# Tail of the hybrid block: loading the two branch outputs for the branch projections (SP loads, high/low split on ACT and DVE, load semaphores)

A Trainium2 kernel in raw Bass, reviewed for correctness before it was run.

## The reference

~~~python
import math
import jax, jax.numpy as jnp
from jax import lax
import numpy as np
D_MODEL = 1024
BATCH = 1
SEQ = 1024
DEPTH = 1
CHUNK = 64
EPS = 1e-6
SSM_HEADS = 16
SSM_HEAD_DIM = 64
SSM_D_INNER = SSM_HEADS * SSM_HEAD_DIM
SSM_GROUPS = 2
SSM_STATE = 128
SSM_CONV = 4
SSM_XBC = SSM_D_INNER + 2 * SSM_GROUPS * SSM_STATE
GDN_HEADS = 8
GDN_DK = 128
GDN_DV = 128
GDN_KEY = GDN_HEADS * GDN_DK
GDN_VAL = GDN_HEADS * GDN_DV
GDN_CONV = 4
GDN_QKV = 2 * GDN_KEY + GDN_VAL
D_FF = 4 * D_MODEL
FFN_CONV = 3
PLE_DIM = 256
IN_SIZES = (SSM_D_INNER, SSM_XBC, SSM_HEADS, GDN_QKV, GDN_VAL, GDN_HEADS, GDN_HEADS, 2 * D_MODEL)
IN_SPLITS = tuple(sum(IN_SIZES[:j + 1]) for j in range(len(IN_SIZES) - 1))
D_IN = sum(IN_SIZES)
kernel_name = 'hybrid_ssd_deltanet_parallel_gated_block'
def rms_norm(x, g):
    xf = x.astype(jnp.float32)
    y = xf * lax.rsqrt(jnp.mean(xf * xf, axis=-1, keepdims=True) + EPS)
    return (y * g.astype(jnp.float32)).astype(x.dtype)
def causal_dwconv(x, w):
    k, c = w.shape
    return lax.conv_general_dilated(
        x, w[:, None, :].astype(x.dtype), window_strides=(1,), padding=[(k - 1, 0)],
        dimension_numbers=('NWC', 'WIO', 'NWC'), feature_group_count=c)
def l2_normalize(x):
    return x * lax.rsqrt(jnp.sum(x * x, axis=-1, keepdims=True) + EPS)
def ssd_chunked(xh, dt, a, bm, cm):
    bsz, s, h, pd = xh.shape
    g, n = bm.shape[2], bm.shape[3]
    r = h // g
    c = s // CHUNK
    xc = (xh * dt[..., None]).reshape(bsz, c, CHUNK, g, r, pd)
    a_dt = jnp.moveaxis((dt * a).reshape(bsz, c, CHUNK, g, r), 2, -1)
    a_cum = jnp.cumsum(a_dt, axis=-1)
    bc = bm.reshape(bsz, c, CHUNK, g, n)
    cc = cm.reshape(bsz, c, CHUNK, g, n)
    causal = jnp.tril(jnp.ones((CHUNK, CHUNK), dtype=bool))
    seg = a_cum[..., :, None] - a_cum[..., None, :]
    lmat = jnp.exp(jnp.where(causal, seg, -jnp.inf))
    scores = jnp.einsum('bclgn,bcsgn->bcgls', cc, bc)
    y_diag = jnp.einsum('bcgrls,bcsgrp->bclgrp', scores[:, :, :, None] * lmat, xc)
    decay_states = jnp.exp(a_cum[..., -1:] - a_cum)
    states = jnp.einsum('bclgn,bcgrl,bclgrp->bcgrpn', bc, decay_states, xc)
    chunk_decay = jnp.exp(a_cum[..., -1])
    def step(carry, inp):
        st, dec = inp
        return carry * dec[..., None, None] + st, carry
    init = jnp.zeros((bsz, g, r, pd, n), jnp.float32)
    _, prev = lax.scan(step, init, (jnp.moveaxis(states, 1, 0), jnp.moveaxis(chunk_decay, 1, 0)))
    prev = jnp.moveaxis(prev, 0, 1)
    y_off = jnp.einsum('bclgn,bcgrpn,bcgrl->bclgrp', cc, prev, jnp.exp(a_cum))
    return (y_diag + y_off).reshape(bsz, s, h, pd)
def mamba2_branch(z, xbc, dt_raw, conv_w, conv_b, dt_bias, a_log, d_skip, norm_g):
    dtype = z.dtype
    xbc = jax.nn.silu(causal_dwconv(xbc, conv_w) + conv_b)
    xs, bm, cm = jnp.split(xbc, [SSM_D_INNER, SSM_D_INNER + SSM_GROUPS * SSM_STATE], axis=-1)
    bsz, s, _ = xs.shape
    f32 = jnp.float32
    xh = xs.reshape(bsz, s, SSM_HEADS, SSM_HEAD_DIM).astype(f32)
    dt = jax.nn.softplus(dt_raw.astype(f32) + dt_bias.astype(f32))
    a = -jnp.exp(a_log.astype(f32))
    y = ssd_chunked(xh, dt, a,
                    bm.reshape(bsz, s, SSM_GROUPS, SSM_STATE).astype(f32),
                    cm.reshape(bsz, s, SSM_GROUPS, SSM_STATE).astype(f32))
    y = y + d_skip.astype(f32)[:, None] * xh
    y = y.reshape(bsz, s, SSM_D_INNER) * jax.nn.silu(z.astype(f32))
    yg = y.reshape(bsz, s, SSM_GROUPS, SSM_D_INNER // SSM_GROUPS)
    yg = yg * lax.rsqrt(jnp.mean(yg * yg, axis=-1, keepdims=True) + EPS)
    return (yg.reshape(bsz, s, SSM_D_INNER) * norm_g.astype(f32)).astype(dtype)
def gated_delta_chunked(q, k, v, g, beta):
    bsz, s, h, dk = q.shape
    dv = v.shape[-1]
    c = s // CHUNK
    def chunks(t):
        return jnp.moveaxis(t.reshape((bsz, c, CHUNK) + t.shape[2:]), 3, 2)
    q = chunks(q) * (dk ** -0.5)
    k = chunks(k)
    v = chunks(v)
    g = chunks(g)
    beta = chunks(beta)
    gc = jnp.cumsum(g, axis=-1)
    lower = jnp.tril(jnp.ones((CHUNK, CHUNK), dtype=bool))
    strict = jnp.tril(jnp.ones((CHUNK, CHUNK), jnp.float32), -1)
    decay = jnp.exp(jnp.where(lower, gc[..., :, None] - gc[..., None, :], -jnp.inf))
    kb = k * beta[..., None]
    a_mat = jnp.einsum('bchid,bchjd->bchij', kb, k) * decay * strict
    t_mat = a_mat + jnp.eye(CHUNK, dtype=jnp.float32)
    rhs = jnp.concatenate([v * beta[..., None], kb * jnp.exp(gc)[..., None]], axis=-1)
    sol = lax.linalg.triangular_solve(t_mat, rhs, left_side=True, lower=True, unit_diagonal=True)
    u, w = jnp.split(sol, [dv], axis=-1)
    qk = jnp.einsum('bchid,bchjd->bchij', q, k) * decay
    q_dec = q * jnp.exp(gc)[..., None]
    k_dec = k * jnp.exp(gc[..., -1:] - gc)[..., None]
    last = jnp.exp(gc[..., -1])
    def step(state, inp):
        u_c, w_c, qk_c, qd_c, kd_c, last_c = inp
        v_new = u_c - jnp.einsum('bhld,bhdv->bhlv', w_c, state)
        o = jnp.einsum('bhld,bhdv->bhlv', qd_c, state) + jnp.einsum('bhij,bhjv->bhiv', qk_c, v_new)
        state = state * last_c[..., None, None] + jnp.einsum('bhld,bhlv->bhdv', kd_c, v_new)
        return state, o
    xs = tuple(jnp.moveaxis(t, 1, 0) for t in (u, w, qk, q_dec, k_dec, last))
    _, o = lax.scan(step, jnp.zeros((bsz, h, dk, dv), jnp.float32), xs)
    return jnp.transpose(o, (1, 0, 3, 2, 4)).reshape(bsz, s, h, dv)
def gdn_branch(qkv, gate, b_raw, a_raw, conv_w, dt_bias, a_log, norm_g):
    dtype = qkv.dtype
    f32 = jnp.float32
    qkv = jax.nn.silu(causal_dwconv(qkv, conv_w)).astype(f32)
    q, k, v = jnp.split(qkv, [GDN_KEY, 2 * GDN_KEY], axis=-1)
    bsz, s, _ = q.shape
    q = l2_normalize(q.reshape(bsz, s, GDN_HEADS, GDN_DK))
    k = l2_normalize(k.reshape(bsz, s, GDN_HEADS, GDN_DK))
    v = v.reshape(bsz, s, GDN_HEADS, GDN_DV)
    beta = jax.nn.sigmoid(b_raw.astype(f32))
    g = -jnp.exp(a_log.astype(f32)) * jax.nn.softplus(a_raw.astype(f32) + dt_bias.astype(f32))
    o = gated_delta_chunked(q, k, v, g, beta)
    o = o * lax.rsqrt(jnp.mean(o * o, axis=-1, keepdims=True) + EPS) * norm_g.astype(f32)
    o = o.reshape(bsz, s, GDN_VAL) * jax.nn.silu(gate.astype(f32))
    return o.astype(dtype)
def setup_inputs(seed: int = 0) -> dict:
    key = jax.random.key(seed)
    ks = iter(jax.random.split(key, 48))
    f32 = jnp.float32
    def nrm(shape, scale):
        return jax.random.normal(next(ks), shape, f32) * scale
    def gain(n):
        return 1.0 + nrm((DEPTH, n), 0.02)
    def dt_bias(n):
        u = jax.random.uniform(next(ks), (DEPTH, n), f32)
        dt = jnp.exp(u * (math.log(0.1) - math.log(1e-3)) + math.log(1e-3))
        return dt + jnp.log(-jnp.expm1(-dt))
    def a_log(n):
        return jnp.log(jax.random.uniform(next(ks), (DEPTH, n), f32, 1.0, 16.0))
    return {
        'x': nrm((BATCH, SEQ, D_MODEL), 1.0),
        'p': nrm((DEPTH, BATCH, SEQ, PLE_DIM), 1.0),
        'g_mix_pre': gain(D_MODEL),
        'w_in': nrm((DEPTH, D_MODEL, D_IN), D_MODEL ** -0.5),
        'conv_ssm_w': nrm((DEPTH, SSM_CONV, SSM_XBC), SSM_CONV ** -0.5),
        'conv_ssm_b': nrm((DEPTH, SSM_XBC), 0.02),
        'ssm_dt_bias': dt_bias(SSM_HEADS),
        'ssm_a_log': a_log(SSM_HEADS),
        'ssm_d': 1.0 + nrm((DEPTH, SSM_HEADS), 0.02),
        'ssm_norm_g': gain(SSM_D_INNER),
        'conv_gdn_w': nrm((DEPTH, GDN_CONV, GDN_QKV), GDN_CONV ** -0.5),
        'gdn_dt_bias': dt_bias(GDN_HEADS),
        'gdn_a_log': a_log(GDN_HEADS),
        'gdn_norm_g': gain(GDN_DV),
        'w_br_ssm': nrm((DEPTH, SSM_D_INNER, D_MODEL), SSM_D_INNER ** -0.5),
        'w_br_gdn': nrm((DEPTH, GDN_VAL, D_MODEL), GDN_VAL ** -0.5),
        'w_out': nrm((DEPTH, D_MODEL, D_MODEL), D_MODEL ** -0.5),
        'g_mix_post': gain(D_MODEL),
        'g_ffn_pre': gain(D_MODEL),
        'w_ffn_gate': nrm((DEPTH, D_MODEL, D_FF), D_MODEL ** -0.5),
        'w_ffn_up': nrm((DEPTH, D_MODEL, D_FF), D_MODEL ** -0.5),
        'conv_ffn_w': nrm((DEPTH, FFN_CONV, D_FF), FFN_CONV ** -0.5),
        'conv_ffn_b': nrm((DEPTH, D_FF), 0.02),
        'w_ffn_down': nrm((DEPTH, D_FF, D_MODEL), D_FF ** -0.5),
        'g_ffn_post': gain(D_MODEL),
        'w_ple_gate': nrm((DEPTH, D_MODEL, D_MODEL), D_MODEL ** -0.5),
        'w_ple_proj': nrm((DEPTH, PLE_DIM, D_MODEL), PLE_DIM ** -0.5),
        'g_ple_post': gain(D_MODEL),
    }
def reference(x, p, g_mix_pre, w_in, conv_ssm_w, conv_ssm_b, ssm_dt_bias, ssm_a_log, ssm_d, ssm_norm_g,
              conv_gdn_w, gdn_dt_bias, gdn_a_log, gdn_norm_g, w_br_ssm, w_br_gdn, w_out, g_mix_post,
              g_ffn_pre, w_ffn_gate, w_ffn_up, conv_ffn_w, conv_ffn_b, w_ffn_down, g_ffn_post,
              w_ple_gate, w_ple_proj, g_ple_post):
    for i in range(DEPTH):
        h = rms_norm(x, g_mix_pre[i])
        proj = h @ w_in[i]
        z, xbc, dt_raw, qkv, gate, b_raw, a_raw, m_gate = jnp.split(proj, IN_SPLITS, axis=-1)
        y_ssm = mamba2_branch(z, xbc, dt_raw, conv_ssm_w[i], conv_ssm_b[i], ssm_dt_bias[i],
                              ssm_a_log[i], ssm_d[i], ssm_norm_g[i])
        y_gdn = gdn_branch(qkv, gate, b_raw, a_raw, conv_gdn_w[i], gdn_dt_bias[i], gdn_a_log[i],
                           gdn_norm_g[i])
        gate_ssm, gate_gdn = jnp.split(jax.nn.sigmoid(m_gate), 2, axis=-1)
        mixed = gate_ssm * (y_ssm @ w_br_ssm[i]) + gate_gdn * (y_gdn @ w_br_gdn[i])
        x = x + rms_norm(mixed @ w_out[i], g_mix_post[i])
        h = rms_norm(x, g_ffn_pre[i])
        act = jax.nn.gelu(causal_dwconv(h @ w_ffn_gate[i], conv_ffn_w[i]) + conv_ffn_b[i], approximate=True)
        f = (act * (h @ w_ffn_up[i])) @ w_ffn_down[i]
        x = x + rms_norm(f, g_ffn_post[i])
        e = jax.nn.sigmoid(x @ w_ple_gate[i]) * (p[i].astype(x.dtype) @ w_ple_proj[i])
        x = x + rms_norm(e, g_ple_post[i])
    return x
_drawn_inputs = setup_inputs
def setup_inputs(seed=0):
    import zlib
    import numpy as np
    out = dict(_drawn_inputs(seed))
    spreads = {}
    factors = {'conv_ssm_b': 2.932,
     'ssm_d': 30.17,
     'ssm_norm_g': 14.146,
     'gdn_norm_g': 23.2,
     'g_mix_post': 3.819,
     'g_ffn_pre': 3.847,
     'conv_ffn_b': 5.469,
     'g_ffn_post': 19.242,
     'g_ple_post': 28.633}
    for name, (base, spread) in spreads.items():
        noise = np.random.default_rng([zlib.crc32(name.encode()), seed]).standard_normal(out[name].shape)
        drawn = base * np.exp(spread * noise) if base else spread * noise
        out[name] = __import__('jax').numpy.asarray(drawn.astype(out[name].dtype))
    for name, factor in factors.items():
        out[name] = (out[name] * factor).astype(out[name].dtype)
    return out
~~~

## The kernel before

This version passed the check below.

Parts that the change does not touch are left out, as marked.

~~~python
import numpy as np
import concourse.bass as bass
from concourse import mybir
from concourse.alu_op_type import AluOpType as ALU
from contextlib import ExitStack
D_MODEL, SEQ = 1024, 1024
P = 128
KD = D_MODEL // P
NCH = SEQ // P
SSM_HEADS, SSM_HEAD_DIM, SSM_GROUPS = 16, 64, 2
HPG = SSM_HEADS // SSM_GROUPS
GDN_HEADS, GDN_DK = 8, 128
PLE_DIM = 256
D_FF = 4096
EPS = 1e-6
XBC_T, QKV_T, Z_T, GATE_T, MG_T = 12, 24, 8, 8, 16
COL_Z, COL_XBC, COL_DT = 0, 1024, 2560
COL_QKV = COL_DT + SSM_HEADS
COL_GATE = COL_QKV + 3072
COL_B = COL_GATE + 1024
COL_A = COL_B + GDN_HEADS
COL_MG = COL_A + GDN_HEADS
ROW_DT, ROW_A, ROW_B, ROW_U = 0, 32, 64, 96
J_XS, J_BC, J_Q, J_K, J_V, J_Z, J_GATE, J_MG = 0, 8, 12, 20, 28, 36, 44, 52
N_SPILL = 68
FFN_GROUPS = D_FF // (2 * P)
NBUF = 4
BIG = 1.0e30
TM_DT, TM_CUM, TM_EXP, TM_BETA, TM_WD, TM_LAST, N_TM = range(7)
def hybrid_block_kernel(nc, x, p, g_mix_pre, w_in, conv_ssm_w, conv_ssm_b, ssm_dt_bias, ssm_a_log, ssm_d, ssm_norm_g,
# ... lines 31 to 34 left out
    ACT = mybir.ActivationFunctionType
    ds = bass.ds
    def scratch(name, shape):
        return nc.dram_tensor(name, shape, f32).ap()
# ... lines 39 to 49 left out
    def sb(name, shape, dt=f32, c=None):
        return (c or ctx).enter_context(nc.sbuf_tensor(name, shape, dt))
    def sem(name):
        return ctx.enter_context(nc.semaphore(name))
# ... lines 54 to 62 left out
    PR = {}
# ... lines 64 to 70 left out
    par_f = par[:, :, :].rearrange("p a b -> p (a b)")
    def pcol(name, i=0):
        return par_f[:, PR[name] + i:PR[name] + i + 1]
    def pcol_at(name, i, it, per):
        return par_f[:, ds(it * per + (PR[name] + i), 1)]
    ps = ctx.enter_context(nc.psum_tensor("ps", [P, 8, 512], f32))
# ... lines 77 to 168 left out
    CUM_A, BETA_U, WD_A, DT_D, CUM_D, EXP_D, EXP_A, EXP_U, WD_D, LAST_D, LAST_A = 0, 8, 16, 24, 40, 56, 72, 80, 88, 104, 120
    TM_COLS = [(CUM_A, TM_CUM, ROW_A, 8), (BETA_U, TM_BETA, ROW_U, 8), (WD_A, TM_WD, ROW_A, 8), (DT_D, TM_DT, ROW_DT, 16),
# ... lines 171 to 249 left out
    N_CONST, N_PARAM_DMA = 15, 12
    def branch_weights(which, n):
        return weights_k((w_br_ssm, w_br_gdn)[which])[:, :, n * 256:(n + 1) * 256]
    y_in, mg_in, res_in, res4_in, out_kept = (
# ... lines 254 to 261 left out
    U_SMALL, U_PROJ = 0, 1
    O_XT = [0, 1, 2, 3, 18, 19, 22, 23]
    O_H = [4, 5, 6, 7, 10, 11, 14, 15]
    O_SMALL, O_XBC0 = 8, 9
    O_P, O_PAR = [26, 27], 30
    O_XBC = 33
    H_SLOTS = [(0, 0), (0, 1), (1, 0), (1, 1)]
    UNUSED = {0: 6, 1: 6, 3: 1}
    O_QKV = O_XBC + XBC_T
    O_TM = O_QKV + 16
    O_QKV1 = O_TM + 2
    O_CUM = O_QKV1 + 4
    O_QKV2 = O_CUM + 3
    O_A = O_QKV2 + 4
    MG_PLAIN = 3
    MG_MIX = MG_T - MG_PLAIN
    O_MG = O_A + 32
    O_MIX = O_MG + MG_PLAIN
    O_BRS = O_MIX + NBUF * MG_MIX
    U_BRS = 1 + N_SPILL
    U_A, U_MG, U_MIX = 1 + J_Z, 1 + J_MG, 1 + J_MG + MG_PLAIN
    def xbc_use(o0, n):
        return O_XBC0 if (o0, n) == (O_XBC, 0) else o0 + n
    PROJ = [("ssm", COL_XBC, 4, J_XS, O_XBC), ("ssm", COL_XBC + 4 * P, XBC_T - 4, J_XS + 4, O_XBC + 4),
            ("gdn", COL_QKV, 16, J_Q, O_QKV), ("gdn", COL_QKV + 16 * P, 4, J_V, O_QKV1),
            ("gdn", COL_QKV + 20 * P, 4, J_V + 4, O_QKV2)]
    A_BUF = O_A % NBUF
# ... lines 289 to 329 left out
    def split_unit(pool, u0, n, it=None, per=0, k=KD):
# ... lines 331 to 348 left out
        waits_met(pool, pool_met)
        nc.gpsimd.tensor_scalar(hi, raw, 1.0, 0.0, ALU.mult, ALU.add).then_inc(split_done, 1)
        pool.wait_ge(split_done, 2 * u + 1 if it is None else it * (2 * per) + (2 * u + 1))
        nc.gpsimd.tensor_tensor(lo, raw, hi.bitcast(f32), ALU.subtract).then_inc(split_done, 1)
    def pe_steps(pe, u, b, ks, mov, lo_from=None, begin=True):
        slot = u % 2
        for k in ks:
            if lo_from is not None:
                pe.wait_ge(lo_done, lo_from + k + 1)
            wh, wl = (w[:, slot, k * P:(k + 1) * P] for w in (w_hi, w_lo))
            for half in range(2):
# ... lines 360 to 394 left out
    HEAD_SP, HEAD_L, TM_SRC, TM_END = 14, 15, 2, 3
# ... lines 396 to 443 left out
    HA = GDN_HEADS // 2
# ... lines 445 to 450 left out
    GIVEN = {
        "sp": (a_in, a_dn[0], a_dn[1], a_dq[0], a_dq[1], in_xbc, in_qk, in_bv, in_kd, in_mq, in_dec, in_z, in_g, in_nt, in_d),
        "pool": (a_seg, seg_done, xd_ready, xcd_ready, s_ssm_dec, s_gdn_dec),
        "pe": (a_sum, a_gram, a_vt, a_kt, r_done, h_done, xt_done, sc_done, ks_done, qs_done, off_done, vn_done, ds_done, o_done,
               diag_done, st_done, yt_done, yssq_done, ot_done),
        "act": (a_sq, a_rs, a_exp, kept_qk, kept_bk, kept_d[0], kept_d[1], kept_n[0], kept_n[1],
                r_copied, bs_copied, dec_exp, vn_copied, osq_done, ysq_done, orst_done, yrs_done, ys_kept, yg_kept),
        "dve": (a_qk, a_bv, a_gd, a_kd, x_scaled, m_ready, x_step, r_step, qs_scaled, y_sum, s_gdn_new, o_sum, s_ssm_new, o_ssq,
                y_mid, o_normed, y_out, yg_out),
# ... lines 460 to 480 left out
    def sp_mixer(sp):
# ... lines 482 to 511 left out
        def load_g(c):
            inverse_kept(sp)
            after(sp, yg_kept, c * 16)
            sp.dma_start(gt[:, :, :], spill_c[:, J_GATE:J_GATE + GATE_T, tokens(c)]).then_inc(in_g, 16)
        def load_inv(c):
# ... lines 517 to 616 left out
    def pe_mixer(pe):
        t = nc.tensor
        PA, PB, PC = 2, 4, 6
# ... lines 620 to 664 left out
        def main(c, more):
# ... lines 666 to 732 left out
            for h in range(GDN_HEADS):
                last = t.transpose(bank(PC, 2)[:, h * P:(h + 1) * P], qs[:, h, :], ident[:, :])
            last.then_inc(ot_done, 1)
            gemm(steps[6])
        ready_to_mix(pe)
# ... lines 738 to 757 left out
    def act_mixer(act):
        a = nc.scalar.activation
        PA, PB, PC = 2, 4, 6
# ... lines 761 to 768 left out
        def copy_r(c):
            for batch in range(2):
                after(act, r_done, c * 2 + batch + 1)
                after(act, h_done, c * 6)
                a(flat(rinv[:, heads_of(batch), :]), bank(PB + batch), ACT.Copy).then_inc(r_copied, 1)
        def copy_bs(c):
            after(act, sc_done, c + 1)
            after(act, st_done, c)
            after(act, m_ready, c * 2)
            a(flat(bs[:, :, :]), bank(PA), ACT.Copy).then_inc(bs_copied, 1)
        def exp_dec(c):
            after(act, seg_done, c * 2 + 2)
            a(dec[:, :, :], dec[:, :, :], ACT.Exp).then_inc(dec_exp, 1)
        def main(c, more):
            for batch in range(2):
                after(act, vn_done, c * 2 + (batch + 1))
                a(flat(rhs[:, heads_of(batch), :]), bank(PA + batch), ACT.Copy).then_inc(vn_copied, 1)
            if c in (1, 3):
                mg_evict({1: 3, 3: 6}[c])
# ... lines 788 to 799 left out
            after(act, o_normed, c)
            a(orst[:, :], orst[:, :], ACT.Ln, scale=1.0 / P, bias=eps_t[:, 0:1]).then_inc(orst_done, 1)
            after(act, yssq_done, c + 1)
            f = flat(yrs)
            a(f, bank(PC)[:, 0:2 * P], ACT.Ln, scale=1.0 / 512, bias=eps_t[:, 0:1]).then_inc(yrs_done, 1)
            after(act, orst_done, c * 2 + 1)
            a(orst[:, :], orst[:, :], ACT.Exp, scale=-0.5).then_inc(orst_done, 1)
            after(act, yrs_done, c * 2 + 1)
            a(f, f, ACT.Exp, scale=-0.5).then_inc(yrs_done, 1)
            if more:
                exp_dec(c + 1)
# ... lines 811 to 814 left out
            after(act, yg_out, c + 1)
            act.dma_start(y_c[:, KD:2 * KD, tokens(c)], gt[:, :, :]).then_inc(yg_kept, 16)
            if c in (1, 3, 4, 5, 6):
                mg_evict({1: 4, 3: 7, 4: 8, 5: 9, 6: 10}[c])
# ... lines 819 to 839 left out
    def dve_mixer(dve):
        v = nc.vector
        PA, PB, PC = 2, 4, 6
# ... lines 843 to 869 left out
        def main(c, more):
# ... lines 871 to 879 left out
            for batch in range(2):
                h = heads_of(batch)
                after(dve, qs_done, c * 2 + (batch + 1))
                after(dve, ot_done, c)
                v.tensor_tensor(qs[:, h, :], hd(bank(PB + batch), HA), wide(head_cols(c, EXP_A + h.start, HA), P),
                                ALU.mult).then_inc(qs_scaled, 1)
# ... lines 886 to 925 left out
            v.tensor_tensor(for_g, for_g, rs_g, ALU.mult).then_inc(y_out, 1)
            after(dve, ot_done, c + 1)
            after(dve, in_g, c * 16 + 16)
            v.scalar_tensor_tensor(out=gt[:, :, :], in0=bank(PC, 2).rearrange("p (h d) -> p h d", h=8), scalar=pcol("gdn_norm_g"),
                                   in1=gt[:, :, :], op0=ALU.mult, op1=ALU.mult).then_inc(yg_out, 1)
            if more:
# ... lines 932 to 939 left out
    A_START = [15, 27, 40, 55, 70, 85, 100, 116]
    A_AT = [(s, s + 3 + (c > 0), s + 8 + (c > 0), s + 11 + (c > 0)) for c, s in enumerate(A_START)]
# ... lines 942 to 994 left out
    def act_a(act):
# ... lines 996 to 1010 left out
        def norms(c):
# ... lines 1012 to 1014 left out
            for k, at in enumerate((8, 0)):
                after(act, a_rs, 4 * c + k + 1)
                a(flat(sqn_a[:, at:at + 8, :]), flat(sqn_a[:, at:at + 8, :]), ACT.Exp, scale=-0.5).then_inc(a_rs, 1)
        def decays(c, nth):
            i, at = c % 2, (8, 0)[nth]
# ... lines 1020 to 1157 left out
    SUB_STEPS = 63
# ... lines 1159 to 1188 left out
    HALF = SEQ // 2
    U_BRG, U_WO, U_F0 = U_BRS + 8, U_BRS + 16, U_BRS + 32
    U_F1 = U_F0 + 6
    Q_BRS = 1 + N_SPILL // 2
    Q_F0 = Q_BRS + 16
    Q_F1 = Q_F0 + 3
    O_BRG, O_WO = O_BRS + 8, O_BRS + 16
    O_WO_PAIR = [[O_WO + i for i in (0, 1, 2, 3)], [O_WO + i for i in (4, 6, 7, 9)]]
# ... lines 1197 to 1199 left out
    FFN_ITERS = (FFN_GROUPS - 2) // 2
    GU_U, DN_U, GU_Q, DN_Q, GU_O, DN_O = 4, 2, 2, 1, 4, 8
    U_LOOP, Q_LOOP, O_LOOP = U_F1 + GU_U + DN_U, Q_F1 + GU_Q + DN_Q, O_F1 + GU_O + DN_O
    PU, PQ, PO = 2 * (GU_U + DN_U), 2 * (GU_Q + DN_Q), 2 * (GU_O + DN_O)
    U_LAST, Q_LAST, O_LAST = U_LOOP + FFN_ITERS * PU, Q_LOOP + FFN_ITERS * PQ, O_LOOP + FFN_ITERS * PO
    O_LAST_PAIR = [[O_LAST + i for i in (0, 1, 2, 3)], [O_LAST + i for i in (4, 5, 7, 8)]]
    U_PP, Q_PP, O_PP = U_LAST + DN_U, Q_LAST + DN_Q, O_LAST + 9
    O_PP_TILE = [O_PP + i for i in (0, 1, 3, 4, 5, 6, 7, 8)]
    O_N3 = [O_LAST + 6, O_PP + 2]
    U_PG, Q_PG, O_PG = U_PP + 2, Q_PP + 1, O_PP + 9
    O_PG_PAIR = [[O_PG + i for i in (0, 1, 2, 3)], [O_PG + i for i in (4, 6, 7, 12)]]
    O_N4 = O_PG + 5
    O_OUT = [O_PG + i for i in (8, 9, 10, 11)]
    O_ET = [O_PG + 14 + i for i in range(4)]
    O_X2T = [O_PG + 18 + i for i in range(4)]
    O_NONE = O_PG + 13
# ... lines 1216 to 1223 left out
    SQUARES = [("n1", 0, 0), ("n1", 0, 1), ("n1", 0, 2), ("n1", 0, 3), ("n1", 1, 0), ("n1", 1, 1),
               ("n2", 0, 0), ("n2", 0, 1), ("n2", 0, 2), ("n2", 0, 3), ("n1", 1, 2), ("n1", 1, 3),
               ("n2", 1, 0), ("n2", 1, 1), ("n2", 1, 2), ("n2", 1, 3)] + \
        [("n3", h, m) for h in range(2) for m in range(4)] + [("n4", 0, m) for m in range(4)]
    ADDED = [s for s in SQUARES if s[2]]
    RS_COUNT = {("n1", 0): 1, ("n2", 0): 2, ("n1", 1): 3, ("n2", 1): 4, ("n3", 0): 5, ("n3", 1): 6, ("n4", 0): 7}
    X1_STEP = {"A0": 3, "A1": 5, "A2": 7, "A3": 8}
    STEP = {"S0": 1, "S1": 2, "S2": 3, "S3": 4, "A0": 5, "S4": 6, "S5": 7, "A1": 8, "S6": 9, "S7": 10, "A2": 11, "A3": 12}
    def acc_of(name, h):
        return {"n1": mg3, "n2": acc3, "n3": fa, "n4": fa}[name][:, h, :]
    def squares_of(name):
        return sq3 if name in ("n1", "n2") else ring3
    def rs_of(name, h):
        return (rs3 if name in ("n1", "n2") else rs4)[:, in_half(h)]
    def e_rows(t):
        return e_all[:, 2 * t:2 * t + 2, 0:HALF]
    def adds_before(name, h):
        return ADDED.index((name, h, 3)) + 1
    def ffn_steps(eng, first, gate_up, down):
        first()
        gate_up(None, 1, U_F1, Q_F1, O_F1)
        down(None, 0, U_F1 + GU_U, Q_F1 + GU_Q, O_F1 + GU_O)
        with eng.Fori(0, FFN_ITERS) as it:
            for i in range(2):
                u, q, o = U_LOOP + i * PU // 2, Q_LOOP + i * PQ // 2, O_LOOP + i * PO // 2
                gate_up(it, 2 + i, u, q, o)
                down(it, 1 + i, u + GU_U, q + GU_Q, o + GU_O)
    wo_blocks = [weights_k(w_out)[:, :, n * 256:(n + 1) * 256] for n in range(4)]
    branch_blocks = [branch_weights(w, n) for w in range(2) for n in range(4)] + wo_blocks + wo_blocks
    w_gate_k, w_up_k, w_pg_k = weights_k(w_ffn_gate), weights_k(w_ffn_up), weights_k(w_ple_gate)
    w_down_k = w_ffn_down.rearrange("l (g k q) n -> g q (l k) n", k=2, q=P)
    w_pp_k = weights_k(w_ple_proj)
    L_Y, L_MIX, L_FFN, L_X2 = KD, 3 * KD, 4 * KD, 5 * KD
    def sp_tail(sp):
        blocks = [2]
        def next_block():
            if blocks[0] < len(branch_blocks):
                load_block(sp, branch_blocks[blocks[0]], Q_BRS, blocks[0])
                blocks[0] += 1
        after(sp, ys_kept, 16 * NCH)
        for i in range(2 * KD):
            if i == KD:
                after(sp, yg_kept, 16 * NCH)
            if i >= 2:
                sp.wait_ge(lo_done, L_Y + i - 1)
            sp.dma_start(ring3[:, i % 2, :], y_cm[i]).then_inc(y_in[i % 2], 16)
            if i == KD - 1:
                next_block()
        sp.wait_ge(spilled[0], uses_spilled(J_MG + MG_PLAIN, 0) + 16 * MG_MIX)
        for i in range(MG_T):
            if i % 2 == 0 and i:
                next_block()
            if i >= 2:
                sp.wait_ge(gated, i - 1)
            else:
                sp.wait_ge(lo_done, L_Y + 2 * KD)
            sp.dma_start(ring3[:, i % 2, :], spill[J_MG + i]).then_inc(mg_in[i % 2], 16)
        b, c = uses(O_WO - 1, 0)
        sp.wait_ge(tile_done[b], c + 1)
        sp.wait_ge(xt_kept, 48)
        sp.dma_start(res3[:, :, :], x_cm.rearrange("k q t -> q k t")).then_inc(res_in[0], 16)
        while blocks[0] < len(branch_blocks):
            next_block()
        def first_load():
            for n in range(3):
                load_block(sp, (w_up_k, w_gate_k)[n % 2][:, :, 0:256], Q_F0, n)
        def gu_load(it, g, u, q, o):
            for i, w in enumerate((w_gate_k, w_up_k)):
                c0 = 256 * g
                src = w[:, :, c0:c0 + 256] if it is None else w[:, :, ds(it * 512 + c0, 256)]
                load_block(sp, src, q, i, it, PQ)
        def dn_load(it, g, u, q, o):
            src = w_down_k[g] if it is None else w_down_k[ds(it * 2 + g, 1)].rearrange("g q k n -> (g q) k n")
            load_block(sp, src, q, 0, it, PQ)
        ffn_steps(sp, first_load, gu_load, dn_load)
        sp.dma_start(res4[:, :, :], p_cm.rearrange("k q t -> q k t")).then_inc(p4_in, 16)
        dn_load(None, FFN_GROUPS - 1, U_LAST, Q_LAST, O_LAST)
        load_block(sp, w_pp_k, Q_PP, 0)
        load_block(sp, w_pg_k[:, :, 0:256], Q_PG, 0)
        def x1_load(h, m):
# ... lines 1304 to 1347 left out
    def pe_half(pe, u, dst, half, mov, lo_from=None, begin=True):
        slot = u % 2
        pe.wait_ge(split_done, 2 * u + 2)
        for k in range(KD):
            if lo_from is not None:
                pe.wait_ge(lo_done, lo_from(k))
            wh, wl = (w[:, slot, k * P:(k + 1) * P] for w in (w_hi, w_lo))
            first = nc.tensor.matmul(dst, wh, mov[0][:, k, in_half(half)], start=(k == 0), stop=False)
# ... lines 1356 to 1382 left out
    def pe_tail(pe):
        mov = (act_hi3, act_lo3)
        for u0, o0, base, y in ((U_BRS, O_BRS, L_Y, mov), (U_BRG, O_BRG, L_Y + KD, (act_hi, act_lo))):
            with pe.Fori(0, 2) as it:
                for n in range(4):
                    pe_unit(pe, u0, o0, n, it, 4, mov=y, ready=(lo_done, base) if n == 0 else None)
        def lone_sum(o, name, h):
            b = wait_buffer(pe, o)
# ... lines 1391 to 1498 left out
            rows_of(pj, O_ET[t], 4 + t)
        for t in range(4):
            rows_of(tile3, O_X2T[t], 4 + t)
    def act_tail(act):
        a = nc.scalar.activation
        def square(name, h, m, src):
            if m == 0:
                dst = acc_of(name, h)
            else:
                i = ADDED.index((name, h, m))
                if i >= 2:
                    act.wait_ge(acc_done, i - 1)
                dst = squares_of(name)[:, i % 2, :]
            a(by_two(dst), src, ACT.Square).then_inc(sq_done, 1)
        def factor(name, h, o):
            b = wait_tile(act, o)
            rs = rs_of(name, h)
            a(rs, ps[:, 2 * b, :], ACT.Ln, scale=1.0 / D_MODEL, bias=eps_t[:, 0:1]).then_inc(tile_free[b], 1)
            act.wait_ge(tile_free[b], uses(o, 0)[1] + 1)
            a(rs, rs, ACT.Exp, scale=-0.5).then_inc(norm_rs, 1)
        def late_factor(name, nth):
            b, _ = uses(O_F0, 3 - nth)
            rs = rs_of(name, 1)
            act.wait_ge(late_sum, nth + 1)
            a(rs, ps[:, 2 * b + 1, :], ACT.Ln, scale=1.0 / D_MODEL, bias=eps_t[:, 0:1]).then_inc(late_ln, 1)
            act.wait_ge(late_ln, nth + 1)
            a(rs, rs, ACT.Exp, scale=-0.5).then_inc(norm_rs, 1)
        after(act, ys_kept, 16 * NCH)
        act.wait_ge(spilled[0], uses_spilled(J_MG + MG_PLAIN, 0) + 16 * (MG_MIX - 1))
        for which, hi in enumerate((act_hi3, act_hi)):
            for k in range(KD):
                if k == 4 and not which:
                    after(act, yg_kept, 16 * NCH)
                act.wait_ge(y_in[k % 2], 16 * (4 * which + k // 2 + 1))
                a(hi[:, k, :], ring3[:, k % 2, :], ACT.Copy, scale=1.0 if which else pcol("ssm_norm_g", k)).then_inc(hi_done, 1)
            if not which:
                count = used_ahead(O_MIX, 0) + MG_MIX
                act.wait_ge(tile_done[0], count)
                a(tile3[:, KD - 1, :], buf(0), ACT.Sigmoid).then_inc(tile_free[0], 1)
                act.wait_ge(tile_free[0], count)
                act.dma_start(spill[J_MG + MG_T - 1], tile3[:, KD - 1, :]).then_inc(spilled[0], 16)
        wait_tile(act, O_BRG - 1)
        for k in range(KD):
            act.wait_ge(mixed, KD + k + 1)
            a(act_hi3[:, k, :], tile3[:, k, :], ACT.Copy).then_inc(hi_done, 1)
        def wo_out(h, m):
            o = O_WO_PAIR[h][m]
            b = wait_tile(act, o)
            if h + m == 0:
                act.wait_ge(lo_done, L_MIX + KD)
            square("n1", h, m, by_two(buf(b)))
            for i in range(2):
                out = a(tile3[:, 2 * m + i, in_half(h)], ps[:, 2 * b + i, :], ACT.Copy, scale=pcol("g_mix_post", 2 * m + i))
            out.then_inc(tile_free[b], 1)
        def x1_squares(h):
            for m in range(4):
                act.wait_ge(x1_step, 8 * h + X1_STEP[f"A{m}"])
                square("n2", h, m, pair_of(tile3, h, m))
            act.dma_start(x1_cm[:, :, in_half(h)].rearrange("k q t -> q k t"), tile3[:, :, in_half(h)]).then_inc(x1_kept, 16)
        def h_high(h, m):
            act.wait_ge(norm_h, 8 * h + 2 * m + 2)
            a(pair_of(act_hi3, h, m), by_two(ring3[:, m % 2, :]), ACT.Copy).then_inc(hi_done, 1)
        for m in range(4):
            wo_out(0, m)
        wo_out(1, 0)
        factor("n1", 0, O_N1)
        wo_out(1, 1)
        x1_squares(0)
        wo_out(1, 2)
        factor("n2", 0, O_N2)
# ... lines 1569 to 1575 left out
        for m in range(4):
            h_high(1, m)
        act.wait_ge(lo_done, L_FFN + KD)
        def gu(it, g, u, q, o):
            for i in range(2):
# ... lines 1581 to 1583 left out
            for i in range(2):
                b, c = uses(o, 2 + i, it, PO)
                act.wait_ge(tile_free[b], c + 1)
                if it is not None or g >= 2:
                    wait_tile(act, o - 1, 0, it, PO)
                a(f_hi[:, g % 2, i, :], ring3[:, i, :], ACT.Copy).then_inc(f_hi_done, 1)
        ffn_steps(act, lambda: gu(None, 0, U_F0, Q_F0, O_F0), gu, lambda *_: None)
        act.wait_ge(p4_in, 16)
        for k in range(2):
            a(p_hi4[:, k, :], res4[:, k, :], ACT.Copy).then_inc(p_hi_done, 1)
        act.wait_ge(f_lo_done, D_FF // P)
        def dn_square(h, m):
            b, c = uses(O_LAST_PAIR[h][m], 0)
            act.wait_ge(tile_free[b], c + 1)
            square("n3", h, m, pair_of(tile3, h, m))
        def pp_out(j):
            b = wait_tile(act, O_PP_TILE[j])
            a(pj[:, j, :], buf(b), ACT.Copy).then_inc(tile_free[b], 1)
        def x2_high(h, m):
            act.wait_ge(x2_step, 12 * h + STEP[f"A{m}"])
            a(pair_of(act_hi3, h, m), pair_of(tile3, h, m), ACT.Copy).then_inc(hi_done, 1)
        for m in range(4):
            dn_square(0, m)
# ... lines 1607 to 1636 left out
        def out_copy(t):
            if t >= 2:
                act.wait_ge(out_kept[0], 16 * (t // 2))
            b = wait_tile(act, O_OUT[t])
            a(out_st[:, 0, :], buf(b), ACT.Copy).then_inc(tile_free[b], 1)
        for m in range(4):
            pg_out(0, m)
# ... lines 1644 to 1654 left out
        for t in range(4):
            b = wait_tile(act, O_ET[t])
            act.wait_ge(e_done, 8 + t + 1)
            if t >= 2:
                act.wait_ge(x_sq, NCH + t - 1)
            a(ring3[:, t % 2, :], buf(b), ACT.Square, accum_out=e_ss[:, t:t + 1]).then_inc(x_sq, 1)
        for t in range(4):
            b = uses(O_ET[t], 0)[0]
            act.wait_ge(x_sq, NCH + t + 1)
            act.sem_inc(tile_free[b], 1)
        act.wait_ge(x_mean, 12 + 2)
        act.wait_ge(x_fac, 3)
        a(e_rs[:, :], e_inv[:, :], ACT.Sqrt).then_inc(x_fac, 1)
    def dve_tail(dve):
        v = nc.vector
        def square_sum(name, h, m):
            i = ADDED.index((name, h, m))
            acc = acc_of(name, h)
            dve.wait_ge(sq_done, SQUARES.index((name, h, m)) + 1)
            if m > 1:
                dve.wait_ge(acc_done, i)
            v.tensor_tensor(acc, acc, squares_of(name)[:, i % 2, :], ALU.add).then_inc(acc_done, 1)
        def scale_add(t, gname, rs, h, step, add):
            dve.wait_ge(norm_rs, RS_COUNT[rs, h])
            for k in range(KD):
                v.scalar_tensor_tensor(out=t[:, k, in_half(h)], in0=t[:, k, in_half(h)], scalar=pcol(gname, k),
                                       in1=rs_of(rs, h), op0=ALU.mult, op1=ALU.mult).then_inc(step, 1)
                if k in (3, 5, 7):
                    dve.wait_ge(step, 12 * h + STEP[f"S{k - 2}"])
                    add(h, (k - 3) // 2, 12 * h)
            dve.wait_ge(step, 12 * h + STEP["S7"])
            add(h, 3, 12 * h)
        for which, (hi, lo) in enumerate(((act_hi3, act_lo3), (act_hi, act_lo))):
            for k in range(KD):
                dve.wait_ge(hi_done, L_Y + KD * which + k + 1)
                h = hi[:, k, :].bitcast(f32)
                if which:
                    v.tensor_tensor(lo[:, k, :], ring3[:, k % 2, :], h, ALU.subtract).then_inc(lo_done, 1)
                else:
                    v.scalar_tensor_tensor(out=lo[:, k, :], in0=ring3[:, k % 2, :], scalar=pcol("ssm_norm_g", k), in1=h,
                                           op0=ALU.mult, op1=ALU.subtract).then_inc(lo_done, 1)
        def mixed_low(k):
            dve.wait_ge(hi_done, L_MIX + k + 1)
            v.tensor_tensor(act_lo3[:, k, :], tile3[:, k, :], act_hi3[:, k, :].bitcast(f32), ALU.subtract).then_inc(lo_done, 1)
        for j in range(8):
            b = wait_tile(dve, O_BRS, j)
            dve.wait_ge(mg_in[j % 2], 16 * (j // 2 + 1))
            if j == KD - 1:
                dve.wait_ge(spilled[0], uses_spilled(J_MG + MG_PLAIN, 0) + 16 * MG_MIX)
            v.tensor_tensor(tile3[:, j, :], buf(b), ring3[:, j % 2, :], ALU.mult).then_inc(tile_free[b], 1)
            dve.wait_ge(tile_free[b], uses(O_BRS, j)[1] + 1)
            v.sem_inc(gated, 1)
            v.sem_inc(mixed, 1)
        for j in range(8):
            b = wait_tile(dve, O_BRG, j)
            dve.wait_ge(mg_in[j % 2], 16 * (4 + j // 2 + 1))
            v.tensor_tensor(ring3[:, j % 2, :], buf(b), ring3[:, j % 2, :], ALU.mult).then_inc(tile_free[b], 1)
            dve.wait_ge(tile_free[b], uses(O_BRG, j)[1] + 1)
            v.tensor_tensor(tile3[:, j, :], tile3[:, j, :], ring3[:, j % 2, :], ALU.add).then_inc(mixed, 1)
            dve.wait_ge(mixed, KD + j + 1)
            v.sem_inc(gated, 1)
            if j:
                mixed_low(j - 1)
        mixed_low(KD - 1)
        def out_norm(h):
            def add(m):
                dve.wait_ge(x1_step, 8 * h + X1_STEP[f"A{m}"] - (2 if m < 3 else 1))
                v.tensor_tensor(pair_of(tile3, h, m), pair_of(tile3, h, m), pair_of(res3, h, m), ALU.add).then_inc(x1_step, 1)
            b, c = uses(O_WO_PAIR[h][3], 0)
            dve.wait_ge(tile_free[b], c + 1)
            dve.wait_ge(norm_rs, RS_COUNT["n1", h])
            dve.wait_ge(res_in[0], 16)
            rs = rs_of("n1", h).unsqueeze(1).broadcast_to([P, 2, HALF])
            for m in range(4):
                v.tensor_tensor(pair_of(tile3, h, m), pair_of(tile3, h, m), rs, ALU.mult).then_inc(x1_step, 1)
                if m:
                    add(m - 1)
            add(3)
        def h_low(h, m):
            dve.wait_ge(hi_done, L_FFN + 4 * h + m + 1)
            v.tensor_tensor(pair_of(act_lo3, h, m), by_two(ring3[:, m % 2, :]), pair_of(act_hi3, h, m).bitcast(f32),
                            ALU.subtract).then_inc(lo_done, 1)
        def ffn_norm(h):
            dve.wait_ge(norm_rs, RS_COUNT["n2", h])
            for m in range(4):
                if m >= 2:
                    dve.wait_ge(lo_done, L_FFN + 4 * h + m - 1)
                for i in range(2):
                    v.scalar_tensor_tensor(out=ring3[:, m % 2, in_half(i)], in0=tile3[:, 2 * m + i, in_half(h)],
                                           scalar=pcol("g_ffn_pre", 2 * m + i), in1=rs_of("n2", h),
                                           op0=ALU.mult, op1=ALU.mult).then_inc(norm_h, 1)
                if m >= 1:
# ... lines 1747 to 1759 left out
        for m in range(1, 4):
            square_sum("n2", 1, m)
        dve.wait_ge(lo_done, L_FFN + 4)
        ffn_norm(1)
        dve.wait_ge(lo_done, L_FFN + KD)
        v.memset(xin3[:, 0:2], 0.0).then_inc(pads_done, 1)
        dve.wait_ge(pads_done, 3)
        def gu(it, g, u, q, o):
            for i in range(2):
                t = 2 * g + i
                def col_of(name, n):
                    return pcol(name, n) if it is None else pcol_at(name, n, it, 4)
                b = wait_tile(dve, o, i, it, PO)
                if it is not None or t > 0:
# ... lines 1774 to 1782 left out
            for i in range(2):
# ... lines 1784 to 1786 left out
                if it is not None or g > 0:
                    dve.wait_ge(f_lo_done, at_it(it, 4, t - 1))
                v.tensor_tensor(ring3[:, i, :], buf(b), fa[:, i, :], ALU.mult).then_inc(tile_free[b], 1)
            for i in range(2):
                t = 2 * g + i
                dve.wait_ge(f_hi_done, at_it(it, 4, t + 1))
                v.tensor_tensor(f_lo[:, g % 2, i, :], ring3[:, i, :], f_hi[:, g % 2, i, :].bitcast(f32), ALU.subtract).then_inc(f_lo_done, 1)
        def dn(it, g, u, q, o):
            for j in range(8):
                b = wait_tile(dve, o, j, it, PO)
                if it is None and g == 0:
                    dve.wait_ge(x1_kept, 32)
                    v.tensor_copy(tile3[:, j, :], buf(b)).then_inc(tile_free[b], 1)
                else:
                    v.tensor_tensor(tile3[:, j, :], buf(b), tile3[:, j, :], ALU.add).then_inc(tile_free[b], 1)
        ffn_steps(dve, lambda: gu(None, 0, U_F0, Q_F0, O_F0), gu, dn)
        for k in range(2):
            dve.wait_ge(p_hi_done, k + 1)
            v.tensor_tensor(p_lo4[:, k, :], res4[:, k, :], p_hi4[:, k, :].bitcast(f32), ALU.subtract).then_inc(p_lo_done, 1)
        def dn_add(h, m):
            b = wait_tile(dve, O_LAST_PAIR[h][m])
            v.tensor_tensor(pair_of(tile3, h, m), by_two(buf(b)), pair_of(tile3, h, m), ALU.add).then_inc(tile_free[b], 1)
        for h in range(2):
            for m in range(4):
# ... lines 1811 to 1814 left out
        def x2_add(h, m, base):
            i = 4 * h + m
            dve.wait_ge(res4_in[i % 2], 16 * (i // 2 + 1))
            v.tensor_tensor(pair_of(tile3, h, m), pair_of(tile3, h, m), by_two(res4[:, i % 2, :]), ALU.add).then_inc(x2_step, 1)
        for h in range(2):
            scale_add(tile3, "g_ffn_post", "n3", h, x2_step, x2_add)
            for m in range(4):
                dve.wait_ge(hi_done, L_X2 + 4 * h + m + 1)
                v.tensor_tensor(pair_of(act_lo3, h, m), pair_of(tile3, h, m), pair_of(act_hi3, h, m).bitcast(f32),
                                ALU.subtract).then_inc(lo_done, 1)
        def e_gate(h, m):
            b, c = uses(O_PG_PAIR[h][m], 0)
# ... lines 1827 to 1830 left out
        def fin_add(h, m, base):
            v.tensor_tensor(pair_of(pj, h, m), pair_of(pj, h, m), pair_of(tile3, h, m), ALU.add).then_inc(fin_step, 1)
        def out_copy(t):
            if t >= 2:
# ... lines 1835 to 1856 left out
    def _(sp):
# ... lines 1858 to 1870 left out
        rows = [("g_mix_pre", g_mix_pre), ("g_mix_post", g_mix_post), ("g_ffn_pre", g_ffn_pre),
                ("g_ffn_post", g_ffn_post), ("g_ple_post", g_ple_post), ("ssm_norm_g", ssm_norm_g),
                ("gdn_norm_g", gdn_norm_g), ("conv_ssm_b", conv_ssm_b), ("conv_ffn_b", conv_ffn_b)]
        for name, v in rows:
# ... lines 1875 to 1926 left out
    def _(pe):
# ... lines 1928 to 1933 left out
        def x_to_channels(t):
            pe.wait_ge(x_in[t % 4], 16 * (t // 4 + 1))
            if t == 4 or t == 5:
                pe.wait_ge(lo_done, t + 3)
                b = uses(O_XT[t], 0)[0]
            else:
                b = wait_buffer(pe, O_XT[t])
            rows_to_channels(b, xrow[:, t, :])
        def h_to_channels(t):
# ... lines 1943 to 1945 left out
            else:
                b = uses(O_H[t], 0)[0]
                pe.wait_ge(lo_done, t - 1)
            i, k = H_SLOTS[t % 4]
            rows_to_channels(b, (ring_b, ring_a)[i][:, k, :])
        def first_half(u, o, half, between):
            b = uses(o, 0)[0]
            pe.wait_ge(split_done, 2 * u + 2)
            pe.wait_ge(lo_done, 4 * half + 4)
            for k in range(KD):
                if k in between:
# ... lines 1957 to 2035 left out
    def _(act):
# ... lines 2037 to 2046 left out
        def h_high(t):
            b = wait_tile(act, O_H[t])
            a(act_hi[:, :, t * P:(t + 1) * P], buf(b).rearrange("p (k t) -> p k t", k=KD), ACT.Copy).then_inc(hi_done, 1)
        for t in range(4):
            token_square(t)
# ... lines 2052 to 2060 left out
        for t in range(4, NCH):
            b = wait_tile(act, O_XT[t])
            a(xt[:, :, (t - 4) * P:(t - 3) * P], buf(b).rearrange("p (k t) -> p k t", k=KD), ACT.Copy).then_inc(tile_free[b], 1)
        for t in (6, 7):
            b, c = uses(O_XT[t], 0)
            act.wait_ge(tile_free[b], c + 1)
        act.dma_start(x_cm[:, :, 512:1024].rearrange("k q t -> q k t"), xt[:, :, :]).then_inc(xt_kept, 16)
        for k in range(2):
            b = wait_tile(act, O_P[k])
            act.wait_ge(x_sq, NCH)
            a(pt[:, k, :], buf(b), ACT.Copy).then_inc(tile_free[b], 1)
        for k in range(2):
            b, c = uses(O_P[k], 0)
# ... lines 2074 to 2079 left out
        def head_rows():
            b = wait_tile(act, O_SMALL)
            act.wait_ge(lo_done, KD)
            nc.scalar.activation(hrow[:, 0, :], buf(b), ACT.Identity, scale=hv[:, 0:1], bias=hv[:, 1:2]).then_inc(tile_free[b], 1)
            act.wait_ge(tile_free[b], uses(O_SMALL, 0)[1] + 1)
            act.sem_inc(tile_free[b], UNUSED[b])
            nc.scalar.activation(hrow[:, 1, :], hrow[:, 0, :], ACT.Abs).then_inc(head_act, 1)
            act.wait_ge(head_act, 1)
            nc.scalar.activation(hrow[:, 1, :], hrow[:, 1, :], ACT.Exp, scale=-1.0).then_inc(head_act, 1)
        head_rows()
        for kind, col, tiles, j0, o0 in PROJ:
            def evict(it, n):
                j = j0 + n
                slot = j % 2
                if it is None:
                    if j >= 2:
                        act.wait_ge(spilled[slot], 16 * (j // 2))
                    else:
                        act.wait_ge(lo_done, KD)
                else:
                    act.wait_ge(spilled[slot], it * 32 + 16 * (j // 2))
# ... lines 2101 to 2119 left out
    def _(dve):
# ... lines 2121 to 2138 left out
        def h_low(t):
            b = uses(O_H[t], 0)[0]
            tok = slice(t * P, t * P + P)
            dve.wait_ge(hi_done, t + 1)
            v.tensor_tensor(act_lo[:, :, tok], buf(b).rearrange("p (k t) -> p k t", k=KD), act_hi[:, :, tok].bitcast(f32),
                            ALU.subtract).then_inc(lo_done, 1)
        token_mean(0)
        dve.wait_ge(grow_in, 16)
# ... lines 2147 to 2152 left out
        h_low(NCH - 1)
        dve.wait_ge(lo_done, KD)
        for b, count in ((0, 1), (1, 1), (2, 3), (3, 3)):
            v.sem_inc(tile_free[b], count)
# ... lines 2157 to 2166 left out
        for kind, col, tiles, j0, o0 in PROJ:
            wname, nt, t0 = ("conv_ssm_w", XBC_T, j0) if kind == "ssm" else ("conv_gdn_w", QKV_T, j0 - J_Q)
            def conv(it, n):
                j = j0 + n
                slot = j % 2
                def col_of(name, i):
                    return pcol(name, i) if it is None else pcol_at(name, i, it, 4)
                o = xbc_use(o0, n)
                b = wait_tile(dve, o, 0, it, 4)
# ... lines 2176 to 2201 left out
_INS = ['x', 'p', 'g_mix_pre', 'w_in', 'conv_ssm_w', 'conv_ssm_b', 'ssm_dt_bias', 'ssm_a_log', 'ssm_d', 'ssm_norm_g',
# ... lines 2203 to 2205 left out
def kernel(**inputs):
# ... lines 2207 to 2212 left out
    for name in _INS:
        a = _np.ascontiguousarray(inputs[name])
        arrays[f"in_{name}_dram"] = a
        args.append(nc.dram_tensor(f"in_{name}_dram", a.shape, _mybir.dt.from_np(a.dtype), kind="ExternalInput").ap())
    out = nc.dram_tensor("out_0_dram", (1, SEQ, D_MODEL), _mybir.dt.float32, kind="ExternalOutput").ap()
# ... lines 2218 to 2221 left out
~~~

## The change

The SSM branch output is no longer streamed block by block through the two slots of `ring3`. It is fetched by four large DMAs straight into `tile3`, which is idle at that point, so its split into high and low parts need not wait for a ring slot to come free. The GDN output keeps the ring and can start loading while the SSM half is still being split. The four bulk loads borrow the existing `y_in` and `mg_in` semaphores, and the later waits on `mg_in` are raised by one load.

~~~diff
--- before.py
+++ after.py
@@ -1253,22 +1253,25 @@
     w_gate_k, w_up_k, w_pg_k = weights_k(w_ffn_gate), weights_k(w_ffn_up), weights_k(w_ple_gate)
     w_down_k = w_ffn_down.rearrange("l (g k q) n -> g q (l k) n", k=2, q=P)
     w_pp_k = weights_k(w_ple_proj)
     L_Y, L_MIX, L_FFN, L_X2 = KD, 3 * KD, 4 * KD, 5 * KD
+    Y_IN = (y_in[0], y_in[1], mg_in[0], mg_in[1])
     def sp_tail(sp):
         blocks = [2]
         def next_block():
             if blocks[0] < len(branch_blocks):
                 load_block(sp, branch_blocks[blocks[0]], Q_BRS, blocks[0])
                 blocks[0] += 1
         after(sp, ys_kept, 16 * NCH)
-        for i in range(2 * KD):
-            if i == KD:
-                after(sp, yg_kept, 16 * NCH)
+        after(sp, ot_done, NCH)
+        for i in range(4):
+            sp.dma_start(tile3[:, 2 * i:2 * i + 2, :], y_cm[2 * i:2 * i + 2].rearrange("k q t -> q k t")).then_inc(Y_IN[i], 16)
+        after(sp, yg_kept, 16 * NCH)
+        for i in range(KD):
             if i >= 2:
-                sp.wait_ge(lo_done, L_Y + i - 1)
-            sp.dma_start(ring3[:, i % 2, :], y_cm[i]).then_inc(y_in[i % 2], 16)
-            if i == KD - 1:
+                sp.wait_ge(lo_done, L_Y + KD + i - 1)
+            sp.dma_start(ring3[:, i % 2, :], y_cm[KD + i]).then_inc(y_in[i % 2], 16)
+            if i == 1:
                 next_block()
         sp.wait_ge(spilled[0], uses_spilled(J_MG + MG_PLAIN, 0) + 16 * MG_MIX)
         for i in range(MG_T):
             if i % 2 == 0 and i:
@@ -1528,11 +1531,16 @@
         for which, hi in enumerate((act_hi3, act_hi)):
             for k in range(KD):
                 if k == 4 and not which:
                     after(act, yg_kept, 16 * NCH)
-                act.wait_ge(y_in[k % 2], 16 * (4 * which + k // 2 + 1))
-                a(hi[:, k, :], ring3[:, k % 2, :], ACT.Copy, scale=1.0 if which else pcol("ssm_norm_g", k)).then_inc(hi_done, 1)
+                if which:
+                    act.wait_ge(y_in[k % 2], 16 * (k // 2 + 2))
+                    a(hi[:, k, :], ring3[:, k % 2, :], ACT.Copy).then_inc(hi_done, 1)
+                else:
+                    act.wait_ge(Y_IN[k // 2], 16)
+                    a(hi[:, k, :], tile3[:, k, :], ACT.Copy, scale=pcol("ssm_norm_g", k)).then_inc(hi_done, 1)
             if not which:
+                act.wait_ge(lo_done, L_Y + KD)
                 count = used_ahead(O_MIX, 0) + MG_MIX
                 act.wait_ge(tile_done[0], count)
                 a(tile3[:, KD - 1, :], buf(0), ACT.Sigmoid).then_inc(tile_free[0], 1)
                 act.wait_ge(tile_free[0], count)
@@ -1690,25 +1698,25 @@
                 h = hi[:, k, :].bitcast(f32)
                 if which:
                     v.tensor_tensor(lo[:, k, :], ring3[:, k % 2, :], h, ALU.subtract).then_inc(lo_done, 1)
                 else:
-                    v.scalar_tensor_tensor(out=lo[:, k, :], in0=ring3[:, k % 2, :], scalar=pcol("ssm_norm_g", k), in1=h,
+                    v.scalar_tensor_tensor(out=lo[:, k, :], in0=tile3[:, k, :], scalar=pcol("ssm_norm_g", k), in1=h,
                                            op0=ALU.mult, op1=ALU.subtract).then_inc(lo_done, 1)
         def mixed_low(k):
             dve.wait_ge(hi_done, L_MIX + k + 1)
             v.tensor_tensor(act_lo3[:, k, :], tile3[:, k, :], act_hi3[:, k, :].bitcast(f32), ALU.subtract).then_inc(lo_done, 1)
         for j in range(8):
             b = wait_tile(dve, O_BRS, j)
-            dve.wait_ge(mg_in[j % 2], 16 * (j // 2 + 1))
+            dve.wait_ge(mg_in[j % 2], 16 * (j // 2 + 2))
             if j == KD - 1:
                 dve.wait_ge(spilled[0], uses_spilled(J_MG + MG_PLAIN, 0) + 16 * MG_MIX)
             v.tensor_tensor(tile3[:, j, :], buf(b), ring3[:, j % 2, :], ALU.mult).then_inc(tile_free[b], 1)
             dve.wait_ge(tile_free[b], uses(O_BRS, j)[1] + 1)
             v.sem_inc(gated, 1)
             v.sem_inc(mixed, 1)
         for j in range(8):
             b = wait_tile(dve, O_BRG, j)
-            dve.wait_ge(mg_in[j % 2], 16 * (4 + j // 2 + 1))
+            dve.wait_ge(mg_in[j % 2], 16 * (4 + j // 2 + 2))
             v.tensor_tensor(ring3[:, j % 2, :], buf(b), ring3[:, j % 2, :], ALU.mult).then_inc(tile_free[b], 1)
             dve.wait_ge(tile_free[b], uses(O_BRG, j)[1] + 1)
             v.tensor_tensor(tile3[:, j, :], tile3[:, j, :], ring3[:, j % 2, :], ALU.add).then_inc(mixed, 1)
             dve.wait_ge(mixed, KD + j + 1)
~~~

## The check

The check is the build for the chip, then a run in the instruction-level simulator with its race detector on. The run must end, and the outputs must be finite and agree with the reference within bounds. The ways it can end:

A. it passes
B. a data race: two accesses to the same memory (SBUF, PSUM or DRAM) that nothing orders, a PSUM bank conflict among them
C. a semaphore race: a wait that different increments can meet, or an increment or clear that is not ordered with a wait and can change what the wait sees
D. deadlock or hang: instructions wait on each other for ever, whether the build finds the cycle, the simulator stops, or the run times out
E. NaN or inf turns up in an output or on the way
F. wrong values: finite, but they differ from the reference by more than the check allows
G. a read of memory that was never written or still holds another tile's data, or an access out of bounds
H. the build refuses the kernel: no space, an operand or instruction that the hardware rules do not allow, or a check of the builder such as low-precision accumulation
I. the chip stops the program with an error

## The review, before the run

**Load semaphores (highest risk).** `Y_IN = (y_in[0], y_in[1], mg_in[0], mg_in[1])` gives each bulk load its own semaphore. ACT waits with `act.wait_ge(Y_IN[k // 2], 16)`. The GDN loop then increments `y_in[i % 2]` again.

In SP's order, load A (`tile3[:, 0:2]`) adds 16 to `y_in[0]`, and the second bulk load adds 16 to `y_in[1]`. SP then waits only for `after(sp, yg_kept, 16 * NCH)` and issues GDN loads 0 and 1. These add 16 to the same two semaphores. The guard `sp.wait_ge(lo_done, L_Y + KD + i - 1)` applies only from `i >= 2`.

`yg_kept` does not close this gap. It is raised by ACT's own store of `gt` inside `main(c)`, which is issued before `act_tail` begins. It therefore says nothing about load A landing, or about ACT having passed its wait for 16.

So A and GDN load 0 can both be in flight on `y_in[0]` while ACT waits there for 16. That 16 can be made of A's increments, the GDN load's, or a mixture. The same holds on `y_in[1]` for k = 2, 3. The Trainium skill's "DMA: Bandwidth & Descriptors" says completion is not FIFO per issuing engine. It asks for one semaphore per in-flight slot, because a later DMA's early completions can fill the count.

The old code was ordered here. Load i waited for `lo_done` of i-2, which followed `hi_done`, which followed the wait on the same `y_in`. The kernel elsewhere also separates loads in flight (`x_in[t % 4]`, `res4_in[i % 2]`, `mg_in[j % 2]`).

**Later waits on `y_in`.** For GDN k = 0 the wait is 16 * 2 = 32, the total of both loads, so it is unambiguous. For k = 2 it is 48, and load 2 is issued only after `lo_done` reaches L_Y + KD + 1, which follows the wait for 32. These are safe.

**`mg_in`.** Bulk loads 2 and 3 put 16 on each. The first gate loads wait for `lo_done` L_Y + 2 * KD, which follows ACT's waits for k = 4..7. DVE's waits become 32, 48, ... and 16 * (4 + j // 2 + 2), matching one extra load. These are safe.

**`tile3` reuse inside the tail.** The sigmoid into `tile3[:, KD - 1, :]` now follows `act.wait_ge(lo_done, L_Y + KD)`, so DVE's last read of that block is done. DVE's products into `tile3[:, j, :]` follow its waits on `mg_in`, whose gate loads SP issues only after `lo_done` reaches L_Y + 2 * KD, and each `lo` waits for ACT's read through `hi_done`. These are safe.

**`tile3` against the mixer.** The new `after(sp, ot_done, NCH)` counts one increment per chunk, 8 in all, and appears to protect mixer buffers under `tile3`. The allocation is not shown, so an overlap with a buffer used after the final transposes cannot be wholly excluded.

**`ring3`.** GDN loads 0 and 1 are its first tail use. Load i >= 2 waits for `lo` of i-2, and gate loads wait for the last GDN `lo`. This is safe.

**Progress.** Moving `next_block()` to i == 1 loads weight block 2. Its predecessor's split depends on the first branch matmul, which waits for the low part of SSM block 0 and so for load A, which SP has already issued. ACT's `yg_kept` wait at k == 4 is fed by a DMA it already issued. No cycle is found.

**Shapes and numerics.** `y_cm[2 * i:2 * i + 2].rearrange("k q t -> q k t")` matches a [128, 2, 1024] slice of `tile3`. The DRAM reads follow `ys_kept` and `yg_kept` at their full counts. The split still uses the same `ssm_norm_g` column for high and low. Dropping `scale=1.0` changes nothing.

The least trusted place is the reuse of `y_in[0]` and `y_in[1]` by GDN loads 0 and 1 while ACT still waits for 16. A correct simulated result would not remove the ambiguity that a race detector looks for.

A 0.14, B 0.13, C 0.66, D 0.02, E 0.01, F 0.02, G 0.01, H 0.01, I 0.00.

Forecast: C

## The result

The version failed with a semaphore race.

~~~text
SemaphoreRace: Activation (I-10471) waits for semaphore $227 y_in0 >= 16, which can be met by SP (I-633) (incremented it to 16) and also by SP (I-638) (incremented it to 32): on hardware the wait may pass after either.
~~~

## The repair

A later version passed the same check. Against the failing version:

~~~diff
--- before.py
+++ after.py
@@ -1261,20 +1261,19 @@
             if blocks[0] < len(branch_blocks):
                 load_block(sp, branch_blocks[blocks[0]], Q_BRS, blocks[0])
                 blocks[0] += 1
         after(sp, ys_kept, 16 * NCH)
         after(sp, ot_done, NCH)
         for i in range(4):
             sp.dma_start(tile3[:, 2 * i:2 * i + 2, :], y_cm[2 * i:2 * i + 2].rearrange("k q t -> q k t")).then_inc(Y_IN[i], 16)
         after(sp, yg_kept, 16 * NCH)
         for i in range(KD):
-            if i >= 2:
-                sp.wait_ge(lo_done, L_Y + KD + i - 1)
+            sp.wait_ge(lo_done, L_Y + (KD + i - 1 if i >= 2 else 2 * i + 2))
             sp.dma_start(ring3[:, i % 2, :], y_cm[KD + i]).then_inc(y_in[i % 2], 16)
             if i == 1:
                 next_block()
         sp.wait_ge(spilled[0], uses_spilled(J_MG + MG_PLAIN, 0) + 16 * MG_MIX)
         for i in range(MG_T):
             if i % 2 == 0 and i:
                 next_block()
             if i >= 2:
                 sp.wait_ge(gated, i - 1)
~~~

## Why

**The fault.** Two loads that can be in flight together raise one semaphore, and ACT waits on that semaphore for the value that the first load alone should supply.

`Y_IN = (y_in[0], y_in[1], mg_in[0], mg_in[1])` lends `y_in[0]` to the first bulk load of `tile3`, which raises it by 16. ACT's SSM split waits for it with `act.wait_ge(Y_IN[k // 2], 16)`, at k = 0 and again at k = 1.

SP does not wait for that split. After the four bulk loads it passes `after(sp, yg_kept, 16 * NCH)` and issues the GDN load with i = 0. That load ends in `.then_inc(y_in[i % 2], 16)`, which takes `y_in[0]` from 16 to 32. The `lo_done` guard stands under `if i >= 2:`, so it does not cover i = 0 or i = 1.

`yg_kept` cannot replace the guard. ACT's stores of `gt` in `main(c)` raise it, and they come before `act_tail` in ACT's program. Its full count shows that the GDN output is in DRAM. It does not show that the bulk load has landed or that ACT has passed its waits.

**The message by count.** On `y_in[0]` the first bulk load reaches 16 and GDN load 0 reaches 32; GDN load 1 goes to `y_in[1]`, and load 2 would reach 48. So SP (I-633) is the bulk load of blocks 0 and 1, and SP (I-638) is GDN load 0. Nothing orders I-638 after ACT's wait for 16, so either increment can meet it.

The same reasoning applies to `y_in[1]`, with the second bulk load, GDN load 1 and ACT's waits at k = 2 and 3. The tool printed only the `y_in0` case.

In the version before, load i waited, from i = 2 on, for the low part of block i - 2. DVE makes that part after ACT's high part, and so after ACT's wait on the same semaphore.

**The repair.** One line does the work: `sp.wait_ge(lo_done, L_Y + (KD + i - 1 if i >= 2 else 2 * i + 2))`.

- For i = 0 it waits for `L_Y + 2`, the low parts of SSM blocks 0 and 1. DVE computes each after `dve.wait_ge(hi_done, L_Y + KD * which + k + 1)`, and ACT raises `hi_done` only after its wait. Both ACT waits on `y_in[0]` for 16 are then past.
- For i = 1 it waits for `L_Y + 4`, which puts ACT's waits at k = 2 and 3 on `y_in[1]` in the past as well.
- For i >= 2 the value is still `L_Y + KD + i - 1`.

The removed `if i >= 2:` and the old wait are the same change. The repair alters nothing else.

This is a cure. It creates a real order, SP's second use of the semaphore after ACT's consumption of the first. The bulk loads into `tile3`, the `mg_in` counts raised by one load and the wait before the sigmoid are unchanged. The repaired version passed with them, so they are not the cause.

**Not settled.** The message does not say whether I-10471 is the wait at k = 0 or at k = 1. Separate semaphores for the bulk loads should also remove the ambiguity (not run). No timings are shown, so how much overlap the repair gives up is unknown.

## On a chip

It could do harm on a chip: increments from GDN load 0 could fill the count to 16 before every engine of the bulk load has landed, and ACT would then read parts of `tile3` that still hold old bytes. The Trainium skill's page "DMA: Bandwidth & Descriptors" reports this effect on trn2 for two DMAs in flight on one semaphore, with a few partitions read stale. No chip run of this kernel is shown, so how often it would happen here is unknown.

## The review in hindsight

The forecast was right, and it named the semaphore, the two loads and the wait that the tool then reported. The deciding step was asking what holds back GDN loads 0 and 1. The review saw that the guard "applies only from `i >= 2`", then tested the one remaining wait, `yg_kept`, and found that it comes from ACT's stores issued before `act_tail`.

It also traced how the old code ordered each load from i = 2 on behind ACT's wait on the same semaphore, which shows exactly what the change dropped. The `mg_in` loans and the later `y_in` waits, which it called safe, are unchanged in the repaired version that passed.

No step in the argument about the fault turned out wrong. The one doubt the review states that fits the 0.13 left on a data race is the `tile3` allocation, which is among the lines left out.

## What to carry to other kernels

When a load borrows a semaphore that another load already raises, find for each wait every increment that can reach its value. Show that the next load is issued only after that wait has passed or after its issuer has waited for the loads that the wait counts, or that the wait takes the total of the loads in flight. A guard that starts at i >= 2 protects ring slots; check what orders the first trips too if the semaphore has already been used. A semaphore that shows a load's source is ready need not say whether the wait on the previous use of the load's completion semaphore has passed.
